# Gated convolution, linear recurrence, attention and feed-forward layers with modulated norms

A Trainium2 kernel in Tile, and a series of changes to it. Each change is traced through the code, then its result is given.

`add` collects weight units and a closure `fn` per step in the list `steps`; the closures are traced later in that order, while `runbg` slips queued work from `bg` between them as credit allows and `flush` empties the queue. Most matrix products run on the Tensor engine as three passes over high and low float32r parts (`mm3`), and the Scalar and Vector engines evacuate PSUM, apply activations and split the results. Working tiles of 128 x 512 share 67 slots of tag "a", and PSUM is divided between 3 banks of tag "mm" and 5 of tag "ax". The conditioning row `crow` passes through Silu once, and 72 `ada_step` products write one column of `mods` each, which `mods_done` turns into shifts and gains. Reads and writes of tiles are ordered as they are traced, and a slot returns after the last access to its tile.

## The inputs

The reference program's inputs, by name, type and shape:

~~~text
x: float32 [1, 512, 1024]
norm1_g: float32 [1, 1024]
w_in: float32 [1, 1024, 6656]
b_in: float32 [1, 6656]
conv_dw_w: float32 [1, 31, 1024]
conv_dw_b: float32 [1, 1024]
conv_ln_g: float32 [1, 1024]
conv_ln_b: float32 [1, 1024]
conv_w_out: float32 [1, 1024, 1024]
conv_b_out: float32 [1, 1024]
lru_conv_w: float32 [1, 4, 1280]
lru_conv_b: float32 [1, 1280]
lru_wa: float32 [1, 16, 80, 80]
lru_ba: float32 [1, 1280]
lru_wx: float32 [1, 16, 80, 80]
lru_bx: float32 [1, 1280]
lru_lambda: float32 [1, 1280]
lru_w_out: float32 [1, 1280, 1024]
w_mix_out: float32 [1, 1024, 1024]
norm2_g: float32 [1, 1024]
ffn_w1: float32 [1, 1024, 2816]
ffn_w3: float32 [1, 1024, 2816]
ffn_w2: float32 [1, 2816, 1024]
norm_f_g: float32 [1024]
c_2: float32 [1, 1024]
w_ada_2: float32 [1, 1024, 9216]
b_ada_2: float32 [1, 9216]
g_pre_2: float32 [1, 3, 1024]
g_post_2: float32 [1, 3, 1024]
w_gu1_2: float32 [1, 1024, 5632]
w_dn1_2: float32 [1, 2816, 1024]
w_gu2_2: float32 [1, 1024, 5632]
w_dn2_2: float32 [1, 2816, 1024]
w_in_2: float32 [1, 1024, 8224]
w_a2_2: float32 [1, 16, 512]
b_a_2: float32 [1, 512]
b_f_2: float32 [1, 16]
g_gla_2: float32 [1, 1024]
w_pa_2: float32 [1, 1024, 1024]
w_pb_2: float32 [1, 1024, 1024]
w_out_2: float32 [1, 1024, 1024]
~~~

## The kernel

This version passes the check below. Parts that the changes do not touch are left out, as marked.

~~~python
from collections import deque
from contextlib import ExitStack, nullcontext
import numpy as np
import concourse.bass as bass
import concourse.tile as tile
from concourse import mybir
from concourse.masks import make_identity
F32 = mybir.dt.float32
F32R = mybir.dt.float32r
BF16 = mybir.dt.bfloat16
U8 = mybir.dt.uint8
I32 = mybir.dt.int32
AF = mybir.ActivationFunctionType
ALU = mybir.AluOpType
AX = mybir.AxisListType
P = 128
T = 512
D = 1024
KT = D // P
NFF = 2816 // P
NRNN = 1280 // P
EPS = 1e-6
FULL = (0, T)
HALVES = ((0, T // 2), (T // 2, T))
_COLS = [
# ... lines 26 to 30 left out
COL = {}
# ... lines 32 to 35 left out
NCOL = _n
def lru_rows(m, k):
    return {m: (0, 0, 0), m - 1: (1, 0, 64), m + 1: (1, 64, 0)}[k]
def build(tc, I, O, dbg=None):
    nc = tc.nc
    ctx = ExitStack()
    PS = bass.MemoryType.PSUM
    cp = ctx.enter_context(tc.tile_pool(name="cp", bufs=1))
    wp = ctx.enter_context(tc.tile_pool(name="wp", bufs=1))
    sp = ctx.enter_context(tc.tile_pool(name="sp", bufs=1))
    ap = ctx.enter_context(tc.tile_pool(name="ap", bufs=1))
    pp = ctx.enter_context(tc.tile_pool(name="pp", bufs=1, space=PS))
    NA = 67
    NST, NHI, NLO = 5, 5, 5
    LA_D, LA_P = 4, 4
    NKEEP = {"w_mix_out": 3, "w_out": 3, "ffn_w2": 2}
# ... lines 52 to 55 left out
    def at(dt=F32, n="a"):
        return ap.tile([P, T], dt, tag="a", bufs=NA, name=nm(n))
    def small(w=4, n="s", dt=F32):
        return sp.tile([P, 8], dt, tag="s", bufs=24, name=nm(n))[:, :w]
    def pmm():
        return pp.tile([P, T], F32, tag="mm", bufs=3, name=nm("mm"))
    def pax():
        return pp.tile([P, T], F32, tag="ax", bufs=5, name=nm("ax"))
    act = nc.scalar.activation
    V = nc.vector
    G = nc.gpsimd
    mm = nc.tensor.matmul
    pcol = cp.tile([P, NCOL], F32, name="pcol")
    nc.scalar.dma_start(pcol, I["pcol"])
    def col(name, j=0, w=1):
        c = COL[name] + j
        return pcol[:, c:c + w]
    ident = cp.tile([P, P], F32, name="ident")
    make_identity(nc, ident)
    ones = cp.tile([P, P], F32, name="ones")
    G.memset(ones, 1.0)
    eps1 = cp.tile([P, 1], F32, name="eps1")
    G.memset(eps1, EPS)
    steps = []
    def add(units, fn, own=0.0, frac=1.0):
        us = sum(u[2] * u[3] / P * 0.647 * frac for u in units if u[0] == "w")
        steps.append((units, fn, us - own))
    def wunits(name, m, ktiles, cut):
        out, k = [], 0
        for c in cut:
            out.append(("w", I[name][m][:, k:k + c, :], c, P, (name, m, k)))
            k += c
        assert k == ktiles
        return out
    def split(src, hi, lo, eng=None):
        h = act(hi, src, AF.Copy)
        (eng or V).tensor_tensor(lo, src, hi, ALU.subtract)
        return h
    def mm3(out, whi, wlo, xh, xl, start, stop):
        mm(out, whi, xh, start=start, stop=False)
        mm(out, whi, xl, start=False, stop=False)
        mm(out, wlo, xh, start=False, stop=stop)
    def gemm(out, W, rhs, r=FULL, k0=0, K=None, M=P):
        K = len(rhs) if K is None else K
        k = k0
        for hi, lo, kc in W:
            for c in range(kc):
                h, l = rhs[k]
                mm3(out, hi[c][:, :M], lo[c][:, :M], h[:, r[0]:r[1]], l[:, r[0]:r[1]], k == 0, k == K - 1)
                k += 1
    bg = deque()
    credit = [0.0]
    NEXT = object()
    def later(us, fn):
        bg.append((us, fn))
    def runbg(us):
        credit[0] = min(credit[0] + us, 8.0)
        while bg and (bg[0] is NEXT or credit[0] >= 0.5 * bg[0][0]):
            it = bg.popleft()
            if it is NEXT:
                break
            credit[0] -= it[0]
            it[1]()
        if not bg:
            credit[0] = min(credit[0], 0.0)
    def flush(W=None):
        while bg:
            it = bg.popleft()
            if it is not NEXT:
                it[1]()
        credit[0] = 0.0
    deferred, now = [], [0]
    def defer(n, fn):
        deferred.append((now[0] + n, fn))
    def run_deferred(limit=None):
        due = [d for d in deferred if limit is None or d[0] <= limit]
        deferred[:] = [d for d in deferred if not (limit is None or d[0] <= limit)]
        for _, fn in due:
            fn()
    ones1 = ones[:, 0:1]
    def rstat(pc, accs, r):
        nt = (r[1] - r[0]) // P
        for i, acc in enumerate(accs):
            for j in range(nt):
                mm(pc[:, i * nt + j:i * nt + j + 1], acc[:, r[0] + P * j:r[0] + P * (j + 1)], ones1,
                   start=True, stop=True)
    def newton(y, t, a):
        V.tensor_tensor(t, y, y, ALU.mult)
        V.scalar_tensor_tensor(t, t, -0.5, a, ALU.mult, ALU.mult)
        V.scalar_tensor_tensor(y, t, 1.5, y, ALU.add, ALU.mult)
    def rsqrt(a, nt):
        y, t = small(nt), small(nt)
# ... lines 148 to 152 left out
    def bcast(y, nt):
        return bcast2(diag(y, nt), nt)
    def diag(y, nt):
        dg = at(n="dg").rearrange("p (n t) -> p n t", t=P)[:, :nt]
        V.tensor_tensor(dg, ident.unsqueeze(1).to_broadcast([P, nt, P]),
                        y.unsqueeze(2).to_broadcast([P, nt, P]), ALU.mult)
        return dg
    def bcast2(dg, nt):
        R = pax()
        mm(R[:, :nt * P], ones, dg.rearrange("p n t -> p (n t)"), start=True, stop=True)
        return R[:, :nt * P]
    def rms_diag(acc, r, scale=1.0 / D, seed=False):
        nt = (r[1] - r[0]) // P
        pc = pax()
        rstat(pc, [acc], r)
        a = small(nt)
        V.tensor_scalar(a, pc[:, :nt], scale, EPS, ALU.mult, ALU.add)
        if not seed:
            return diag(rsqrt(a, nt), nt)
        y, t = small(nt), small(nt)
        act(t, pc[:, :nt], AF.Sqrt, bias=eps1, scale=scale)
        V.reciprocal(y, t)
        newton(y, t, a)
        return diag(y, nt)
    def rms_rows(acc, r, scale=1.0 / D, seed=False):
        return bcast2(rms_diag(acc, r, scale, seed), (r[1] - r[0]) // P)
    def sumsq(acc, src, r, first, scale=1.0, eng=None):
        eng = eng or V
        if first:
            return act(acc[:, r[0]:r[1]], src, AF.Square, scale=scale)
        else:
            t = at(n="sq")
            s = act(t[:, r[0]:r[1]], src, AF.Square, scale=scale)
            eng.tensor_tensor(acc[:, r[0]:r[1]], acc[:, r[0]:r[1]], t[:, r[0]:r[1]], ALU.add)
            return s
    def pairs(n):
        return [(at(F32R, "hi"), at(F32R, "lo")) for _ in range(n)]
    def rs(t, r):
        return t[:, r[0]:r[1]]
    dcol = {}
    def derive(name, w, fn):
        t = cp.tile([P, w], F32, name="d_" + name)
        fn(t)
        dcol[name] = t
        return t
    def half(src, w):
        return lambda t: V.tensor_scalar(t, col(src, 0, w), 0.5, None, ALU.mult)
    def mk_brx(t):
        V.tensor_tensor(t, col("b_in", 16, 10), col("lru_conv_w", 0, 40).rearrange("p (j d) -> p j d", d=4)[:, :, 3],
                        ALU.mult)
        V.tensor_tensor(t, t, col("lru_conv_b", 0, 10), ALU.add)
    def mk_decay(t):
        lam = col("lru_lambda", 0, 10)
        e, w, w2, s = (cp.tile([P, 10], F32, name=nm("lam")) for _ in range(4))
        act(e, lam, AF.Abs)
# ... lines 208 to 221 left out
    def derive_all():
        derive("hb_in", 52, half("b_in", 52))
        derive("hdw", 8 * 31, half("conv_dw_w", 8 * 31))
        derive("hba", 10, half("lru_ba", 10))
        derive("hbx", 10, half("lru_bx", 10))
        derive("brx", 10, mk_brx)
        derive("ndec", 10, mk_decay)
        derive("pdec", 10, lambda t: G.tensor_scalar(t, dcol["ndec"], -1.0, None, ALU.mult))
    mods = cp.tile([P, 72], F32, name="mods")
    crow = cp.tile([P, D], F32, name="crow")
    gp = cp.tile([P, 24], F32, name="gp")
    gq = cp.tile([P, 24], F32, name="gq")
    gfp = cp.tile([P, 8], F32, name="gfp")
    ada = {"n": 0}
    def ada_step():
        n = ada["n"]
        if n >= 72:
            return
        ada["n"] += 1
        def fn(W):
            w = W[0][:, 0]
            if n == 0:
                with tc.issue_after(EV[0].ins):
                    act(crow, crow, AF.Silu)
            V.scalar_tensor_tensor(w, w, 1.0, crow, ALU.mult, ALU.mult, accum_out=mods[:, n:n + 1])
        add([("raw", I["w_ada"][n], 1, D)], fn, own=1.2)
    X = [at(n=f"x{m}") for m in range(KT)]
    H = {}
    def start(loads):
        loads(1)
# ... lines 252 to 257 left out
    def start_tiles():
        H["xg"] = pairs(KT)
        acc = at(n="acc")
        last = H["w0"]
        for m in range(KT):
            h, l = H["xg"][m]
            g = col("norm1_g", m)
            with tc.issue_after(last):
                act(h, X[m], AF.Copy, scale=g)
            V.scalar_tensor_tensor(l, X[m], g, h, ALU.mult, ALU.subtract)
            last = sumsq(acc, X[m], FULL, m == 0).ins
            H["sq", m] = last
        derive_all()
        R = rms_rows(acc, FULL)
        H["R"] = at(n="R")
        H["R_last"] = act(H["R"], R, AF.Copy).ins
    def behind(hold):
        return tc.issue_after(H["h_last"]) if hold else nullcontext()
    late = []
    def norm_h(m0):
        def fn(W):
            if m0 == 0:
                nc.gpsimd.dma_start(crow, I["c_2"].partition_broadcast(P))
                H["h"] = pairs(KT)
            ts = []
            for m in (m0, m0 + 1):
                t = at(n="ht")
                V.scalar_tensor_tensor(t, X[m], col("norm1_g", m), H["R"], ALU.mult, ALU.mult)
                act(H["h"][m][0], t, AF.Copy)
                ts.append(t)
            for m in (m0, m0 + 1):
                h, l = H["h"][m]
                H["h_last"] = V.tensor_tensor(l, ts[m - m0], h, ALU.subtract).ins
            if m0 + 2 == KT:
                for f in late:
                    f()
                late[:] = [None]
        return fn
    def raw_end(W):
        del H["xg"], H["R"]
    def raw_z(W, t):
        ps = pmm()
        gemm(ps, W, H["xg"])
        V.tensor_tensor(t, ps, H["R"], ALU.mult)
        return t
    def delay(acc, u, d, w, b, first=False):
        if d == 0:
            act(acc, u, AF.Identity, bias=b, scale=w)
        elif first:
            V.memset(acc[:, 0:d], 0.0)
            act(acc[:, d:], u[:, :T - d], AF.Copy, scale=w)
        else:
            V.scalar_tensor_tensor(acc[:, d:], u[:, :T - d], w, acc[:, d:], ALU.mult, ALU.add)
    CV = [None] * KT
    EV = [None]
    def glu_step(m, raw=False):
        st = {}
        def fa(W):
# ... lines 316 to 318 left out
            else:
                pa = pmm()
                gemm(pa, W, H["h"])
            EV[0] = act(st["a"], pa, AF.Identity, bias=col("b_in", m))
        def fg(W):
            u = at(n="th")
            if raw:
                pg = raw_z(W, u)
            else:
                pg = pmm()
                gemm(pg, W, H["h"])
            act(u, pg, AF.Tanh, bias=dcol["hb_in"][:, 8 + m:9 + m], scale=0.5)
            V.scalar_tensor_tensor(u, u, 1.0, st["a"], ALU.add, ALU.mult)
            cv = {}
            def taps(d0, d1):
                def f():
                    if d0 == 0:
                        cv["p"] = [pax(), pax()]
                    for d in range(d0, d1):
                        w = dcol["hdw"][:, m * 31 + 30 - d:m * 31 + 31 - d]
                        acc = cv["p"][d % 2]
                        delay(acc, u, d, w, col("conv_dw_b", m), first=d < 2)
                return f
            def total():
                CV[m] = at(n="cv")
                act(CV[m], cv["p"][0], AF.Copy)
                V.tensor_tensor(CV[m], CV[m], cv["p"][1], ALU.add)
            def convolve():
# ... lines 347 to 365 left out
    XB = [None] * NRNN
    XBP = [None] * NRNN
    XBN = [None] * NRNN
    def rx_step(j, raw=False):
        def fn(W):
            z, xb = at(n="rx"), at(n="xb")
            if raw:
                pz = raw_z(W, z)
                act(xb, pz, AF.Identity, bias=dcol["brx"][:, j:j + 1], scale=col("lru_conv_w", j * 4 + 3))
                EV[0] = act(z, pz, AF.Identity, bias=col("b_in", 16 + j))
                XB[j] = xb
                if late != [None]:
                    late.append(lambda: rest(z, xb, True))
                else:
                    rest(z, xb)
                return
            pz = pmm()
            gemm(pz, W, H["h"])
            act(z, pz, AF.Identity, bias=col("b_in", 16 + j))
            EV[0] = act(xb, pz, AF.Identity, bias=dcol["brx"][:, j:j + 1], scale=col("lru_conv_w", j * 4 + 3))
            XB[j] = xb
            rest(z, xb)
        def rest(z, xb, hold=False):
            with behind(hold):
                delay(xb, z, 1, col("lru_conv_w", j * 4 + 2), None)
# ... lines 391 to 410 left out
    GT = {}
    def gate_step(g, m):
        j = g * 5 + m
        def fn(W):
            (hi, lo, kc), = W
            for q, nmq in ((0, "hba"), (1, "hbx")):
                pg = pmm()
                mm3(pg, hi[2 * q], lo[2 * q], *XBP[j], True, False)
                mm3(pg, hi[2 * q + 1], lo[2 * q + 1], *XBN[j], False, True)
                th = at(n="gt")
                act(th, pg, AF.Tanh, bias=dcol[nmq][:, j:j + 1], scale=0.5)
                GT[q, j] = th
            r, ith = GT[0, j], GT[1, j]
            tt = at(n="tt")
            act(tt, r, AF.Tanh, bias=dcol["pdec"][:, j:j + 1], scale=dcol["pdec"][:, j:j + 1])
            act(r, r, AF.Exp, bias=dcol["ndec"][:, j:j + 1], scale=dcol["ndec"][:, j:j + 1])
            a2 = at(n="a2")
            GT[3, g] = act(a2, r, AF.Square)
            V.scalar_tensor_tensor(tt, a2, 1.0, tt, ALU.add, ALU.mult)
            V.scalar_tensor_tensor(XB[j], ith, 1.0, XB[j], ALU.add, ALU.mult)
            GT[2, j] = tt
        add([("w", I["lru_w"][j], 4, P)], fn, own=1.4)
    def scan_step(g):
        def fn(W):
            with tc.issue_after(EV[0].ins):
                for m in range(5):
                    j = g * 5 + m
                    act(GT[2, j], GT[2, j], AF.Sqrt, scale=0.25)
            for m in range(5):
                j = g * 5 + m
                V.tensor_tensor(XB[j], XB[j], GT[2, j], ALU.mult)
                V.tensor_tensor_scan(XB[j], GT[0, j], XB[j], 0.0, ALU.mult, ALU.add)
        add([], fn, own=9.4)
    HB = [None] * NRNN
    def rg_step(j):
        def fn(W):
            pz = pmm()
            gemm(pz, W, H["h"])
            ge = at(n="ge")
            EV[0] = act(ge, pz, AF.Gelu_apprx_tanh, bias=col("b_in", 26 + j))
            V.tensor_tensor(ge, ge, XB[j], ALU.mult)
            HB[j] = (at(F32R, "hbh"), at(F32R, "hbl"))
            split(ge, *HB[j])
        add(wunits("w_in", 26 + j, KT, [8]), fn, own=1.4)
    pool_steps = [0, 0]
    for it in ("g0 r0 r1 r2 r3 r4 g1 a0 r5 a1 g2 a2 r6 a3 g3 a4 r7 r8 s0 g4 r9 b0 g5 b1 g6 b2 g7 b3 b4 "
               "q0 q1 s1 q2 q3 q4 q5 q6 q7 q8 q9").split():
        n = int(it[1])
        if it in ("g0", "r0", "r1", "r2", "r3", "r4"):
            {"g": glu_step, "r": rx_step}[it[0]](n, raw=True)
            if it in ("r1", "r2", "r3"):
                for m in {"r1": (0, 2), "r2": (4,), "r3": (6,)}[it]:
                    add([], norm_h(m), own=2.9 + (12.0 if m == 6 else 0.0))
            if it == "r4":
                pool_steps[0] = len(steps)
                add([], raw_end)
            continue
        {"g": glu_step, "r": rx_step, "q": rg_step, "s": scan_step, "a": lambda m: gate_step(0, m),
         "b": lambda m: gate_step(1, m)}[it[0]](n)
    YB = [None] * KT
    def yb_step(m):
        st = {}
        def fz(W):
            pz = pmm()
            gemm(pz, W, H["h"])
            th = at(n="thb")
            act(th, pz, AF.Tanh, bias=dcol["hb_in"][:, 44 + m:45 + m], scale=0.5)
            st["th"] = th
        def fy(W):
            py = pmm()
            gemm(py, W, HB)
            V.scalar_tensor_tensor(st["th"], st["th"], 1.0, py, ALU.add, ALU.mult)
            YB[m] = st["th"]
        add(wunits("w_in", 44 + m, KT, [8]), fz)
        add(wunits("lru_w_out", m, NRNN, [5, 5]), fy, own=0.6)
        if m % 2:
            ada_step()
    U2 = []
    def ln_mean():
        pc = pax()
        rstat(pc, [H["cs"]], FULL)
        y = small(4)
        V.tensor_scalar(y, pc[:, :4], 1.0 / D, None, ALU.mult)
        H["mean"] = bcast(y, 4)
        H["lnv"] = at(n="lnv")
    def ln_var(m):
        V.tensor_tensor(CV[m], CV[m], H["mean"], ALU.subtract)
        sumsq(H["lnv"], CV[m], FULL, m == 0)
    def ln_rstd():
        H["lnr"] = rms_rows(H["lnv"], FULL)
    def ln_out(m):
        V.tensor_tensor(CV[m], CV[m], H["lnr"], ALU.mult)
        act(CV[m], CV[m], AF.Silu, bias=col("conv_ln_b", m), scale=col("conv_ln_g", m))
        U2.append((at(F32R, "u2h"), at(F32R, "u2l")))
        split(CV[m], *U2[m])
    def ln_push(W):
        later(0.9, ln_mean)
        for m in range(KT):
            later(1.4, lambda m=m: ln_var(m))
        later(3.0, ln_rstd)
        for m in range(KT):
            later(1.4, lambda m=m: ln_out(m))
    for m in range(KT):
        yb_step(m)
        if m == 0:
            add([], ln_push)
    M1, TA = [], [None] * KT
    def ga_step(m):
        def fn(W):
            pz = pmm()
            gemm(pz, W, H["h"])
            TA[m] = at(n="tha")
            act(TA[m], pz, AF.Tanh, bias=dcol["hb_in"][:, 36 + m:37 + m], scale=0.5)
        add(wunits("w_in", 36 + m, KT, [8]), fn)
        ada_step()
    def ya_step(m):
        def fn(W):
            py = pmm()
            gemm(py, W, U2)
            y = at(n="ya")
            act(y, py, AF.Identity, bias=col("conv_b_out", m))
            V.scalar_tensor_tensor(y, TA[m], 1.0, y, ALU.add, ALU.mult)
            V.tensor_tensor(y, y, YB[m], ALU.add)
            hi, lo = at(F32R, "m1h"), at(F32R, "m1l")
            act(hi, y, AF.Copy, scale=0.5)
            V.scalar_tensor_tensor(lo, y, 0.5, hi, ALU.mult, ALU.subtract)
            M1.append((hi, lo))
        add(wunits("conv_w_out", m, KT, [8]), fn, own=1.8)
        ada_step()
    pool_steps[1] = len(steps)
    front = [len(steps)]
    for m in range(KT):
        ga_step(m)
    ln_steps = pool_steps[1] - 20, len(steps)
    add([], flush)
    for m in range(KT):
        ya_step(m)
    def frac(r):
        return (r[1] - r[0]) / T
    def product(name, src, cuts, done, ms, r, own, back=False, between=None):
        st = {}
        K = sum(cuts)
        todo = []
        k0 = 0
        for c in cuts:
            todo += [(m, k0, c) for m in ms]
            k0 += c
        if back:
            todo.reverse()
        count = {m: 0 for m in ms}
        for m, k0, c in todo:
            count[m] += 1
            n = count[m]
            def fn(W, m=m, k0=k0, c=c, n=n):
                if n == 1:
                    st[m] = pmm()
                (hi, lo, _), = W
                for k in range(c):
                    h, l = src[k0 + k]
                    mm3(rs(st[m], r), hi[k], lo[k], rs(h, r), rs(l, r), n == 1 and k == 0,
                        n == len(cuts) and k == c - 1)
                if n == len(cuts):
                    done(rs(st[m], r), m, r)
            add([("w", I[name][m][:, k0:k0 + c, :], c, P, (name, m, k0))], fn, frac=frac(r),
                own=own if n == len(cuts) else 0.0)
            if between:
                between()
    edges = []
    def boundary(name, src, cuts, done, nfull, epi, first_half=None, between=None):
        for m in range(nfull):
            product(name, src, cuts, done, [m], FULL, 0.6, between=between)
        last = list(range(nfull, KT))
        product(name, src, cuts, done, last, HALVES[0], 0.34)
        e0 = len(steps)
        add([], lambda W: bg.extend(epi(HALVES[0])))
        product(name, src, cuts, done, last, HALVES[1], 0.34, back=True)
        add([], flush)
        add([], lambda W: bg.extend(epi(HALVES[1])))
        if first_half:
            first_half(HALVES[0])
        add([], flush)
        edges.append((e0, len(steps)))
    def acc_sumsq(key, src, m, r, scale=1.0):
        if key not in H:
            H[key] = at(n="acc")
            H[key, "seen"] = set()
        seen = H[key, "seen"]
        first = all(t not in seen for t in range(r[0], r[1], T // 2))
        seen.update(range(r[0], r[1], T // 2))
        sumsq(H[key], src, r, first, scale=scale)
    def mix_g(m):
        h, l = H["xg"][m]
        act(h, X[m], AF.Copy, scale=col("norm2_g", m))
        V.scalar_tensor_tensor(l, X[m], col("norm2_g", m), h, ALU.mult, ALU.subtract)
    def mix_steps():
        def done(ps, m, r):
            if m == 0:
                H["xg"] = pairs(KT)
            V.tensor_tensor(X[m], X[m], ps, ALU.add)
            mix_g(m)
            acc_sumsq("acc", X[m], m, FULL)
        for m in range(KT):
            product("w_mix_out", M1, [8], done, [m], FULL, 2.9)
            ada_step()
    def n2_rows(W):
        R = rms_rows(H["acc"], FULL)
        H["R"] = at(n="R")
        act(H["R"], R, AF.Copy)
        del H["acc"]
    def n2_tiles(m0):
        def f():
            if m0 == 0:
                H["h"] = M1
            for m in range(m0, m0 + 2):
                t = at(n="ht")
                V.scalar_tensor_tensor(t, X[m], col("norm2_g", m), H["R"], ALU.mult, ALU.mult)
                post_split(m, t, FULL)
        return f
    def n2_end(W):
        flush()
        del H["xg"], H["R"]
        SH[0] = lambda m: mods[:, m:m + 1]
    def ffn_raw(u, PF, j):
        st = {}
        ug, uu = u(j)
        def fg(W):
            pg = pmm()
            gemm(pg, W, H["xg"])
            s = st["s"] = at(n="fs")
            V.tensor_tensor(s, pg, H["R"], ALU.mult)
            act(s, s, AF.Silu)
        def fu(W):
            pu = pmm()
            gemm(pu, W, H["xg"])
            t = at(n="fu")
            V.tensor_tensor(t, pu, H["R"], ALU.mult)
            V.tensor_tensor(t, t, st["s"], ALU.mult)
            PF.append((at(F32R, "pfh"), at(F32R, "pfl")))
            split(t, *PF[j])
        add([ug], fg, own=0.7)
        add([uu], fu, own=2.1)
        ada_step()
    def normed(r, R, pre):
        def grp(m0):
            def f():
                ts = []
                for m in range(m0, m0 + 4):
                    t = at(n="ht")
                    pre(m, rs(t, r), R[0])
                    ts.append(t)
                for m in range(m0, m0 + 4):
                    post_split(m, rs(ts[m - m0], r), r)
            return f
        return [(3.3, grp(0)), (3.3, grp(4))]
    SH = [None]
    def post_split(m, t, r):
        h, l = H["h"][m]
        h, l = rs(h, r), rs(l, r)
        if SH[0] is None:
            split(t, h, l)
        else:
            sh = SH[0](m)
            act(h, t, AF.Identity, bias=sh)
            V.scalar_tensor_tensor(l, t, sh, h, ALU.add, ALU.subtract)
    CUT22 = [8, 7, 7]
    NH = 6
    NF = 4
    def ffn_pair(u, PF, j, r, back=False, between=None):
        st = {}
        def fin():
            s = rs(st["s"], r)
            V.tensor_tensor(s, s, rs(st["u"], r), ALU.mult)
            if j >= len(PF):
                PF.append((at(F32R, "pfh"), at(F32R, "pfl")))
            h, l = PF[j]
            split(s, rs(h, r), rs(l, r))
        def fg(W):
            pg = pmm()
            gemm(rs(pg, r), W, H["h"], r)
            st["s"] = at(n="fs")
            act(rs(st["s"], r), rs(pg, r), AF.Silu)
            if back:
                fin()
        def fu(W):
            st["u"] = pmm()
            gemm(rs(st["u"], r), W, H["h"], r)
            if not back:
                fin()
        ug, uu = u(j)
        two = [(ug, fg), (uu, fu)]
        for i, (w, f) in enumerate(two[::-1] if back else two):
            add([w], f, frac=frac(r), own=1.2 * frac(r) if i else 0.0)
            if between:
                between()
    def ffn_first(u, PF):
        def f(r):
            for j in range(NH):
                ffn_pair(u, PF, j, r) if r[0] == 0 else ffn_pair(u, PF, NH - 1 - j, r, True)
        return f
    def ffn_rest(u, PF, between=None):
        ffn_first(u, PF)(HALVES[1])
        for j in range(NH, NFF):
            ffn_pair(u, PF, j, FULL, between=between)
    PF1, PF2, PF3 = [], [], []
    u1 = lambda j: wunits("ffn_w1", j, KT, [8]) + wunits("ffn_w3", j, KT, [8])
    u2 = lambda j: wunits("w_gu1", j, KT, [8]) + wunits("w_gu1", NFF + j, KT, [8])
    u3 = lambda j: wunits("w_gu2", j, KT, [8]) + wunits("w_gu2", NFF + j, KT, [8])
    NR = 3
    mix_steps()
    add([], n2_rows)
    for j in range(NR):
        ffn_raw(u1, PF1, j)
        if j == 0:
            add([], lambda W: bg.extend((2.9, n2_tiles(m)) for m in range(0, KT, 2)))
    add([], n2_end)
    def ada_between():
        H["ada"] = H.get("ada", 0.0) + 0.85
        while H["ada"] >= 1.0:
            H["ada"] -= 1.0
            ada_step()
    for j in range(NR, NFF):
        ffn_pair(u1, PF1, j, FULL, between=ada_between)
    def mods_done(W):
        V.tensor_tensor(mods, mods, col("b_ada_2", 0, 72), ALU.add)
        for i in range(3):
            c = slice(8 * i, 8 * i + 8)
            V.scalar_tensor_tensor(gp[:, c], mods[:, 24 * i + 8:24 * i + 16], 1.0, col("g_pre_2", 8 * i, 8),
                                   ALU.add, ALU.mult)
            V.scalar_tensor_tensor(gq[:, c], mods[:, 24 * i + 16:24 * i + 24], 0.5 if i != 1 else 1.0,
                                   col("g_post_2", 8 * i, 8), ALU.mult, ALU.mult)
        V.tensor_tensor(gfp, gp[:, 0:8], col("norm_f_g", 0, 8), ALU.mult)
    def ffn1_done(ps, m, r):
        V.tensor_tensor(rs(X[m], r), rs(X[m], r), ps, ALU.add)
        acc_sumsq("acc", rs(X[m], r), m, r)
        acc_sumsq("acc2", rs(X[m], r), m, r, scale=col("norm_f_g", m))
    def nf_half(r):
        R, R1 = [None], [None]
        def f0():
            if r[0] == 0:
                H["h"] = PF1[:KT]
            nt = (r[1] - r[0]) // P
            pc = pax()
            rstat(pc, [H["acc"], H["acc2"]], r)
            a, b = small(nt), small(nt)
            V.tensor_scalar(a, pc[:, :nt], 1.0 / D, EPS, ALU.mult, ALU.add)
            r1 = rsqrt(a, nt)
            V.scalar_tensor_tensor(b, pc[:, nt:2 * nt], 1.0 / D, r1, ALU.mult, ALU.mult)
            V.tensor_tensor(b, b, r1, ALU.mult)
            V.tensor_scalar(b, b, EPS, None, ALU.add)
            r2 = rsqrt(b, nt)
            V.tensor_tensor(r2, r2, r1, ALU.mult)
            R[0] = bcast(r2, nt)
            R1[0] = bcast(r1, nt)
        def pre(m, t, R):
            V.scalar_tensor_tensor(t, rs(X[m], r), gfp[:, m:m + 1], R, ALU.mult, ALU.mult)
        def xs():
            for m in range(KT):
                V.scalar_tensor_tensor(rs(X[m], r), rs(X[m], r), col("norm_f_g", m), R1[0], ALU.mult, ALU.mult)
            if r[1] == T:
                del H["acc"], H["acc2"]
        return [(2.5, f0)] + normed(r, R, pre) + [(3.2, xs)]
    def ada_rest():
        ada_step()
        if ada["n"] == 72 and "end" not in ada:
            ada["end"] = True
            add([], mods_done)
    boundary("ffn_w2", PF1, CUT22, ffn1_done, NF, nf_half, ffn_first(u2, PF2), ada_rest)
# ... lines 778 to 785 left out
    def post_half(i, src, last=False):
        def epi(r):
            Y = H["Y"]
            Ry, R = [None], [None]
            nt = (r[1] - r[0]) // P
            def f0():
                Ry[0] = rms_diag(H["accy"], r, seed=last and r[1] == T)
            def upd(m0):
                def f():
                    for m in range(m0, m0 + 2):
                        y, x = rs(Y[m], r), rs(X[m], r)
                        V.tensor_tensor(y, y, Ry[0], ALU.mult)
                        V.tensor_tensor(x, x, y, ALU.add)
                        if last:
                            nc.sync.dma_start(O["out"][m][:, r[0]:r[1]], x)
                        else:
                            acc_sumsq("accx", x, m, r)
# ... lines 803 to 808 left out
            def f1():
                Ry[0] = bcast2(Ry[0], nt)
            def f3():
                R[0] = bcast2(R[0], nt)
            def pre(m, t, R):
                V.scalar_tensor_tensor(t, rs(X[m], r), gp[:, 8 * (i + 1) + m:8 * (i + 1) + m + 1], R,
                                       ALU.mult, ALU.mult)
            def end():
                if r[1] == T:
                    del H["accy"], H["Y"]
                    H.pop("accx", None)
# ... lines 820 to 825 left out
    HK, HV, HD = 128, 256, 64
    reset = cp.tile([P, T], U8, name="reset")
# ... lines 828 to 830 left out
    LEVELS = [64, 32, 16, 8, 4, 2, 1]
    lmask = cp.tile([P, 7, P], U8, name="lmask")
    maskb = cp.tile([P, P], BF16, name="maskb")
    identb = cp.tile([P, P], BF16, name="identb")
# ... lines 835 to 855 left out
    Q, K_, LA, S = [None] * 4, [None] * 4, [None] * 4, {}
    VA, VB, OA, OAP, RW = [[], []], [[], []], [], [], {}
    QH, KH, PR, PTT, OB = {}, {}, {}, {}, [None] * KT
    def small_half(r):
        def fn(W):
            ps = pmm()
            gemm(ps[0:48, r[0]:r[1]], W, H["h"], r, M=48)
            if "al" not in S:
                S["al"], S["fz"] = at(n="al"), at(n="fz")
            act(S["al"][0:16, r[0]:r[1]], ps[0:16, r[0]:r[1]], AF.Copy)
            act(S["fz"][32:48, r[0]:r[1]], ps[32:48, r[0]:r[1]], AF.Identity, bias=col("b_f_2")[32:48])
# ... lines 867 to 870 left out
    def fox_qk(h2, isq, r=FULL, row=True):
        def fn(W):
            ps = pmm()
            gemm(rs(ps, r), W, H["h"], r)
            for e in range(2):
                h = 2 * h2 + e
                L = QH if isq else KH
                if h not in L:
                    L[h] = (at(F32R, "qa" if isq else "ka"), at(F32R, "qb" if isq else "kb"))
                    if isq:
                        G.memset(L[h][0][HD:HD + 2].bitcast(F32), 1.0)
                a, b = (rs(t, r) for t in L[h])
                hi, lo = a[0:HD], b[HD:] if isq else b[0:HD]
                copy = b[0:HD] if isq else b[HD:]
                pe = ps[e * HD:(e + 1) * HD, r[0]:r[1]]
                if isq:
                    act(hi, pe, AF.Copy, scale=HD ** -0.5)
                    V.scalar_tensor_tensor(lo, pe, HD ** -0.5, hi, ALU.mult, ALU.subtract)
                else:
                    split(pe, hi, lo)
                act(copy, hi, AF.Copy)
                if not isq and row:
                    fox_row(h)
        add(wunits("w2fm", (16 if isq else 24) + h2, KT, [8]), fn, frac=frac(r), own=1.2 * frac(r))
    NPRE, NQA = 1, 3
# ... lines 896 to 905 left out
    def qa_step(j, isq, r=FULL):
        def fn(W):
            ps = pmm()
            gemm(rs(ps, r), W, H["h"], r)
            L = Q if isq else K_
            if L[j] is None:
                L[j] = at(n="qk")
            act(rs(L[j], r), rs(ps, r), AF.Copy, scale=HK ** -0.5 if isq else 1.0)
# ... lines 914 to 916 left out
    xd = ctx.enter_context(tc.tile_pool(name="xd", bufs=1, space=bass.MemoryType.DRAM)).tile([KT, P, T], F32, name="xd")
# ... lines 918 to 936 left out
    def forget(W):
# ... lines 938 to 940 left out
        F = at(n="F")
# ... lines 942 to 973 left out
    VST = {}
    def v_steps(g, dst, k0=0, k1=4, heads=False):
        st = VST.setdefault(g, {})
        for kp in range(k0, k1):
            def fn(W, kp=kp):
                if kp == 0:
                    st["ps"] = [pax() for _ in range(4)]
                (hi, lo, kc), = W
                for c in range(2):
                    k = 2 * kp + c
                    h, l = H["h"][k]
                    for t in range(4):
                        sl = slice(t * P, (t + 1) * P)
                        o = st["ps"][t]
                        mm(o, h[:, sl], hi[c], start=k == 0, stop=False)
                        mm(o, l[:, sl], hi[c], start=False, stop=False)
                        mm(o, h[:, sl], lo[c], start=False, stop=k == 7)
                if kp == 3:
                    for t in range(4):
                        dst.append((at(F32R, "vh"), at(F32R, "vl")))
                        if heads:
                            for i, v in enumerate(dst[t]):
                                v = v.rearrange("p (h q c) -> p h q c", q=2, c=HD)
                                z = st["ps"][t][:, i * T // 2:(i + 1) * T // 2].rearrange("p (h c) -> p h c", c=HD)
                                split(z, v[:, :, 0], v[:, :, 1])
                        else:
                            split(st["ps"][t], *dst[t])
            add([("w", I["w2v"][g, kp], 2, T)], fn, own=2.4 if kp == 3 else 0.0)
    def r_step(j):
        def fn(W):
            ps = pmm()
            gemm(ps, W, H["h"])
            w = at(n="rw")
            act(w, ps, AF.Tanh, scale=0.5)
            V.scalar_tensor_tensor(w, w, 1.0, ps, ALU.add, ALU.mult)
            RW[j] = w
        add(wunits("w2fm", 8 + j, KT, [8]), fn, own=0.6)
    ITAU = 1.0 / 16.0
    def gla_level(h, l):
        def f():
            m = LEVELS[l]
            b, q, k = LA[h], Q[h], K_[h]
            n = T // (2 * m)
            v = lambda t: t.rearrange("p (n c) -> p n c", c=2 * m)
            if l == 0:
                S["A", h] = at(n="A")
                G.memset(S["A", h], 0.0)
            E = at(n="E")
            bv, ev = v(b), v(E)
            ref = bv[:, :, m - 1:m].to_broadcast([P, n, m])
            V.tensor_tensor(ev[:, :, :m], ref, bv[:, :, :m], ALU.subtract)
            V.tensor_tensor(ev[:, :, m:], bv[:, :, m:], ref, ALU.subtract)
            act(E, E, AF.Exp, scale=ITAU)
            V.tensor_tensor(ev[:, :, :m], ev[:, :, :m], v(k)[:, :, :m], ALU.mult)
            V.tensor_tensor(ev[:, :, m:], ev[:, :, m:], v(q)[:, :, m:], ALU.mult)
            S["E", h, l] = E
        return f
    def gla_join(h, l):
        def f():
            m = LEVELS[l]
            E = S.pop(("E", h, l))
            ps = pax()
            for j in range(4):
                sl = slice(j * P, (j + 1) * P)
                mm(ps[:, sl], E[:, sl], E[:, sl], start=True, stop=True)
            A3, p3 = (t.rearrange("p (n t) -> p n t", t=P) for t in (S["A", h], ps))
            if m == 64:
                V.tensor_copy(A3[0:64, :, 64:], p3[0:64, :, 64:])
            else:
                V.copy_predicated(A3, lmask[:, l - 1].unsqueeze(1).to_broadcast([P, 4, P]), p3)
        return f
    def gla_diag(h):
        def f():
            ps = pax()
            for j in range(4):
                sl = slice(j * P, (j + 1) * P)
                mm(ps[:, sl], K_[h][:, sl], Q[h][:, sl], start=True, stop=True)
            A3, p3 = (t.rearrange("p (n t) -> p n t", t=P) for t in (S["A", h], ps))
            V.copy_predicated(A3, lmask[:, 6].unsqueeze(1).to_broadcast([P, 4, P]), p3)
        return f
    def gla_off(h):
        def f():
# ... lines 1056 to 1076 left out
            A = S.pop(("A", h))
# ... lines 1078 to 1085 left out
    def gla_out(h):
        def f():
            AT = S.pop(("AT", h))
            acc = at(n="acc")
            os = []
            for i in range(2):
                ps = pax()
                c = slice((h % 2) * HV + i * P, (h % 2) * HV + (i + 1) * P)
                for j in range(4):
                    vh, vl = VA[h // 2][j]
                    mm3(ps[:, j * P:], vh[:, c], vl[:, c], *AT[j], j == 0, j == 3)
                o = at(n="oa")
                act(o, ps, AF.Copy)
                sumsq(acc, ps, FULL, i == 0)
                os.append(o)
            S["o", h] = os, rms_diag(acc, FULL, 1.0 / HV)
        return f
    def gla_norm(h):
        def f():
            os, dg = S.pop(("o", h))
            R = bcast2(dg, 4)
            for i, o in enumerate(os):
                j = 2 * h + i
                V.scalar_tensor_tensor(o, o, col("g_gla_2", j), R, ALU.mult, ALU.mult)
                V.scalar_tensor_tensor(o, o, 0.5, RW.pop(j), ALU.mult, ALU.mult)
                OA.append(o)
        return f
    def oa_split(W):
        while OA:
            OAP.append((at(F32R, "oah"), at(F32R, "oal")))
            split(OA.pop(0), *OAP[-1])
    def push(fs):
        add([], lambda W: bg.extend(fs))
    def gla(h):
# ... lines 1120 to 1177 left out
        def fn(W):
            if n < 16:
                fox_scores(n)
            if 0 <= n - 2 < 16:
                fox_out(n - 2)
            if 0 <= n - 1 < 16:
                fox_trans(n - 1)
# ... lines 1185 to 1187 left out
        def fn(W):
            ps = pmm()
            gemm(ps, W, H["h"])
            TG[m] = at(n="mg")
            act(TG[m], ps, AF.Tanh, scale=0.5)
        add(wunits("w2fm", wj, KT, [8]), fn)
    def val_b(m):
        def fn(W):
            ps = pmm()
            gemm(ps, W, OB)
            V.scalar_tensor_tensor(TG[m], TG[m], 1.0, ps, ALU.add, ALU.mult)
            T2[m] = TG[m]
        add(wunits("w_pb", m, KT, [8]), fn, own=0.6)
    def val_a(m):
        def fn(W):
            ps = pmm()
            gemm(ps, W, OAP)
            y = TG[m]
            V.scalar_tensor_tensor(y, y, 1.0, ps, ALU.add, ALU.mult)
            V.tensor_tensor(y, y, T2[m], ALU.add)
            hi, lo = at(F32R, "mh"), at(F32R, "ml")
            act(hi, y, AF.Copy, scale=0.5)
            V.scalar_tensor_tensor(lo, y, 0.5, hi, ALU.mult, ALU.subtract)
            MG.append((hi, lo))
# ... lines 1212 to 1279 left out
    def dma_to(n):
        while pos["d"] < min(n, len(flat)):
            kind, src, kc, w = flat[pos["d"]][0][:4]
            st = wp.tile([P, 8 * P], F32, tag="st", bufs=NST, name=nm("st"))
# ... lines 1284 to 1294 left out
    def prep_next(step):
# ... lines 1296 to 1301 left out
        else:
# ... lines 1303 to 1310 left out
            else:
                hi = wp.tile([P, 8 * P], F32R, tag="whi", bufs=NHI, name=nm("whi"))
                lo = wp.tile([P, 8 * P], F32R, tag="wlo", bufs=NLO, name=nm("wlo"))
# ... lines 1314 to 1357 left out
def pack(inputs):
    f = {k: np.asarray(v) for k, v in inputs.items()}
    A = {}
# ... lines 1361 to 1413 left out
def kernel(**inputs):
# ... lines 1415 to 1418 left out
    I = {n: nc.dram_tensor(n, a.shape, mybir.dt.from_np(a.dtype), kind="ExternalInput").ap()
         for n, a in arrays.items()}
    out = nc.dram_tensor("out", (KT, P, T), F32, kind="ExternalOutput").ap()
# ... lines 1422 to 1427 left out
~~~

## The check

Each version is built for the chip and then run in the instruction-level simulator with its race detector on. The run must end, and the outputs must be finite and agree with the reference within bounds. A version can fail by a data race (a PSUM bank conflict among them), a semaphore race, a deadlock, NaN or inf, wrong values, a read of memory that it has not written, or a refusal by the build. The simulator fills memory that was never written with NaN and refuses most reads of bytes that still belong to an earlier tile. Tile gives a tile its slot at its first write; tiles of one tag take their slots in the order in which the code first writes them, while other ready work may be reordered; a deadlock over slots is found when the kernel is built.

## Change 1, to the kernel above

~~~diff
--- before.py
+++ after.py
@@ -293,8 +293,6 @@
                     f()
                 late[:] = [None]
         return fn
-    def raw_end(W):
-        del H["xg"], H["R"]
     def raw_z(W, t):
         ps = pmm()
         gemm(ps, W, H["xg"])
@@ -463,7 +461,6 @@
                     add([], norm_h(m), own=2.9 + (12.0 if m == 6 else 0.0))
             if it == "r4":
                 pool_steps[0] = len(steps)
-                add([], raw_end)
             continue
         {"g": glu_step, "r": rx_step, "q": rg_step, "s": scan_step, "a": lambda m: gate_step(0, m),
          "b": lambda m: gate_step(1, m)}[it[0]](n)
@@ -603,9 +600,8 @@
         act(h, X[m], AF.Copy, scale=col("norm2_g", m))
         V.scalar_tensor_tensor(l, X[m], col("norm2_g", m), h, ALU.mult, ALU.subtract)
     def mix_steps():
+        H["xg"] = pairs(KT)
         def done(ps, m, r):
-            if m == 0:
-                H["xg"] = pairs(KT)
             V.tensor_tensor(X[m], X[m], ps, ALU.add)
             mix_g(m)
             acc_sumsq("acc", X[m], m, FULL)
@@ -628,7 +624,6 @@
         return f
     def n2_end(W):
         flush()
-        del H["xg"], H["R"]
         SH[0] = lambda m: mods[:, m:m + 1]
     def ffn_raw(u, PF, j):
         st = {}
~~~

The change drops `raw_end` with its step and the deletes of `H["xg"]` and `H["R"]`, and allocates the mix phase's `H["xg"]` in the body of `mix_steps` instead of in `done`. Two things are to be checked: whether `raw_z`, `mix_g` and `ffn_raw` each find in `H["xg"]` the pairs meant for them, and whether the 67 slots of tag "a" suffice for the tiles live at once.

`add` only stores `fn`; the body of `mix_steps` runs while `steps` is built. `start(loads)` needs the loader over the finished list, so `start_tiles` runs afterwards and its `H["xg"] = pairs(KT)` replaces the pairs of `mix_steps`. `raw_z`, `mix_g` and `ffn_raw` all use the pairs of `start_tiles`. The values fit, but a slot returns only after the last access, so these 16 tiles stay live until `ffn_raw`.

When `r7` asks for `xb`, `X` holds 8 slots, `H["xg"]` 16, `H["h"]` 16, `XB` 7, and `GT[0, j]` and `GT[2, j]` of `a0` to `a4` 10: 57 of 67. `z`, the `XBP` and `XBN` pairs kept for `gate_step(1, m)` and the convolution tiles must share the other ten.

`scan_step(0)` would free `GT`, but its Sqrt stands behind `EV[0]`, the write of `xb` in `r8`, later in the tag's order. A `total` traced later needs a `cv` behind `xb`, so its `ax` banks stay held. In any order `yb_step(7)` would need 8 + 16 + 16 + 20 (`HB`) + 7 of `YB` = 67 beside the convolution's tiles. The build deadlocks.

Verdict: it deadlocks.

Result: the version deadlocked.

~~~text
DeadlockException: Deadlock detected!
Tile ax_267_1160 (needed by I-1162, InstMemset from kernel.py::305) is waiting for a slot of tag 'ax' of pool 'pp' (bufs=5); all of that tag's slots are held by ax_187_767, ax_188_768, ax_225_957, ax_226_958, ax_266_1159.
[cut]
~~~

## Change 2, to the kernel above

~~~diff
--- before.py
+++ after.py
@@ -293,8 +293,6 @@
                     f()
                 late[:] = [None]
         return fn
-    def raw_end(W):
-        del H["xg"], H["R"]
     def raw_z(W, t):
         ps = pmm()
         gemm(ps, W, H["xg"])
@@ -463,7 +461,6 @@
                     add([], norm_h(m), own=2.9 + (12.0 if m == 6 else 0.0))
             if it == "r4":
                 pool_steps[0] = len(steps)
-                add([], raw_end)
             continue
         {"g": glu_step, "r": rx_step, "q": rg_step, "s": scan_step, "a": lambda m: gate_step(0, m),
          "b": lambda m: gate_step(1, m)}[it[0]](n)
@@ -628,7 +625,6 @@
         return f
     def n2_end(W):
         flush()
-        del H["xg"], H["R"]
         SH[0] = lambda m: mods[:, m:m + 1]
     def ffn_raw(u, PF, j):
         st = {}
~~~

The change removes `raw_end`, the step that ran it, and the line in `n2_end` that deletes `H["xg"]` and `H["R"]`. Two things are to be checked: whether the tiles behind `H["xg"]` and `H["R"]` give their slots of tag "a" back in time for later tiles, and whether `pool_steps[0]` and the steps after it remain right with one step fewer in the list.

`del H["xg"], H["R"]` removes two dictionary entries and emits no instruction; a slot is released when all accesses to its tile are done. The last reader of the first 16 `xg` tiles and of the first `R` is `raw_z` in `r4`, since the steps from `g1` on call `gemm` with `H["h"]`. The 17 slots return there. In `yb_step(7)` `X` 8, `H["h"]` 16, `HB` 20 and `YB` 8 then hold 52 of 67 beside the convolution's tiles, just as in the kernel above, whose accesses are the same.

In the mix phase `done` binds 8 new pairs when `m == 0`, before `mix_g` writes them, and `n2_rows` binds a new `R` before `ffn_raw` reads it. Their last readers are the three `ffn_raw` pairs and the `n2_tiles` work that `flush` in `n2_end` empties, so nothing later keeps them.

`pool_steps[0] = len(steps)` is evaluated before the removed `add`, so its number is unchanged and now names the first step of `g1`. The removed step had no units and 0.0 of credit. `pool_steps[1]`, `ln_steps` and `edges` come from later values of `len(steps)` and shift with their steps.

Verdict: it passes the check.

Result: the version passed the check.

## Change 3, to the kernel above

~~~diff
--- before.py
+++ after.py
@@ -463,7 +463,6 @@
                     add([], norm_h(m), own=2.9 + (12.0 if m == 6 else 0.0))
             if it == "r4":
                 pool_steps[0] = len(steps)
-                add([], raw_end)
             continue
         {"g": glu_step, "r": rx_step, "q": rg_step, "s": scan_step, "a": lambda m: gate_step(0, m),
          "b": lambda m: gate_step(1, m)}[it[0]](n)
~~~

The change stops adding the `raw_end` step after `r4`, while the function itself and the delete in `n2_end` stay. Two things are to be checked: whether `pool_steps[0]` still marks a right position in `steps`, and whether the first `H["xg"]` and `H["R"]` tiles release their slots before the tag "a" runs short, although the names live on until `mix_steps` and `n2_rows` rebind them.

`pool_steps[0] = len(steps)` stands before the dropped `add([], raw_end)`, so it keeps its value and now points at the first step of `g1`. The dropped step had an empty unit list, which means no weight load and 0.0 of credit. Every later mark, `pool_steps[1]`, `front`, `ln_steps` and `edges`, is taken from `len(steps)` when it is reached, and so moves together with the steps it marks.

The names `H["xg"]` and `H["R"]` live on, yet a Python name holds no slot; the release depends on the accesses that were traced. After `raw_z` of `r4` no step up to `mix_steps` touches the 16 tiles of the first pairs or the first `R`, because `g1` and its successors read `H["h"]`. Those 17 slots are free when `yb_step(7)` needs `X` 8, `H["h"]` 16, `HB` 20 and `YB` 8, together 52 of 67 beside the convolution's tiles, just as in the kernel above, whose accesses are the same.

`done` rebinds `H["xg"]` at `m == 0` ahead of `mix_g`, and `n2_rows` rebinds `H["R"]` ahead of `ffn_raw`. Both keys therefore exist when `n2_end` deletes them, and each reader met tiles written for it.

Verdict: it passes the check.

Result: the version passed the check.

## Change 4, on top of change 2

~~~diff
--- before.py
+++ after.py
@@ -240,9 +240,6 @@
         ada["n"] += 1
         def fn(W):
             w = W[0][:, 0]
-            if n == 0:
-                with tc.issue_after(EV[0].ins):
-                    act(crow, crow, AF.Silu)
             V.scalar_tensor_tensor(w, w, 1.0, crow, ALU.mult, ALU.mult, accum_out=mods[:, n:n + 1])
         add([("raw", I["w_ada"][n], 1, D)], fn, own=1.2)
     X = [at(n=f"x{m}") for m in range(KT)]
@@ -497,7 +494,10 @@
         H["lnr"] = rms_rows(H["lnv"], FULL)
     def ln_out(m):
         V.tensor_tensor(CV[m], CV[m], H["lnr"], ALU.mult)
-        act(CV[m], CV[m], AF.Silu, bias=col("conv_ln_b", m), scale=col("conv_ln_g", m))
+        s = act(CV[m], CV[m], AF.Silu, bias=col("conv_ln_b", m), scale=col("conv_ln_g", m))
+        if m == 0:
+            with tc.issue_after(s.ins):
+                act(crow, crow, AF.Silu)
         U2.append((at(F32R, "u2h"), at(F32R, "u2l")))
         split(CV[m], *U2[m])
     def ln_push(W):
@@ -600,9 +600,8 @@
         act(h, X[m], AF.Copy, scale=col("norm2_g", m))
         V.scalar_tensor_tensor(l, X[m], col("norm2_g", m), h, ALU.mult, ALU.subtract)
     def mix_steps():
+        H["xg"] = pairs(KT)
         def done(ps, m, r):
-            if m == 0:
-                H["xg"] = pairs(KT)
             V.tensor_tensor(X[m], X[m], ps, ALU.add)
             mix_g(m)
             acc_sumsq("acc", X[m], m, FULL)
~~~

The change moves the Silu of `crow` from the first `ada_step` into `ln_out(0)`, and allocates the mix phase's `H["xg"]` in the body of `mix_steps`. Two things are to be checked: whether `H["xg"]` holds the intended, written pairs when `raw_z` and `ffn_raw` read it, and whether every `ada_step` product queued by `yb_step` and `ga_step` reads `crow` after its Silu.

The body of `mix_steps` runs while `steps` is built, and `start_tiles`, which belongs to the later run with its `loads`, rebinds `H["xg"]`. With no assignment left in `done`, `raw_z`, `mix_g` and `ffn_raw` all use the written pairs of `start_tiles`. Their 16 slots stay taken until `ffn_raw`.

The first `ada_step` follows `yb_step(1)`. Its two steps earn 5.18 + 5.87 = 11.05 of credit, against 0.9 + 8 x 1.4 + 3.0 = 15.1 queued ahead of `ln_out(0)`, so column 0 uses `crow` without Silu. That would spoil values in a run, but slots are settled earlier, at the build.

At `xb` of `r7`, `X` 8, `H["xg"]` 16, `H["h"]` 16, `XB` 7 and `GT` 10 hold 57 of 67 slots; `z`, the waiting `XBP` and `XBN` pairs and convolution tiles must share the other ten. `GT` is freed by `scan_step(0)`, whose Sqrt is behind `EV[0]`, the write of `xb` in `r8`, itself behind `r7`. A `total` traced later needs a `cv` behind it, so its `ax` banks stay held. In any order `yb_step(7)` would need 8 + 16 + 16 + 20 (`HB`) + 7 of `YB` = 67 beside the convolution's tiles: deadlock.

Verdict: it deadlocks.

Result: the version deadlocked.

~~~text
DeadlockException: Deadlock detected!
Tile ax_267_1160 (needed by I-1162, InstMemset from kernel.py::302) is waiting for a slot of tag 'ax' of pool 'pp' (bufs=5); all of that tag's slots are held by ax_187_767, ax_188_768, ax_225_957, ax_226_958, ax_266_1159.
[cut]
~~~

## Change 5, on top of change 2

~~~diff
--- before.py
+++ after.py
@@ -240,9 +240,6 @@
         ada["n"] += 1
         def fn(W):
             w = W[0][:, 0]
-            if n == 0:
-                with tc.issue_after(EV[0].ins):
-                    act(crow, crow, AF.Silu)
             V.scalar_tensor_tensor(w, w, 1.0, crow, ALU.mult, ALU.mult, accum_out=mods[:, n:n + 1])
         add([("raw", I["w_ada"][n], 1, D)], fn, own=1.2)
     X = [at(n=f"x{m}") for m in range(KT)]
@@ -497,7 +494,10 @@
         H["lnr"] = rms_rows(H["lnv"], FULL)
     def ln_out(m):
         V.tensor_tensor(CV[m], CV[m], H["lnr"], ALU.mult)
-        act(CV[m], CV[m], AF.Silu, bias=col("conv_ln_b", m), scale=col("conv_ln_g", m))
+        s = act(CV[m], CV[m], AF.Silu, bias=col("conv_ln_b", m), scale=col("conv_ln_g", m))
+        if m == 0:
+            with tc.issue_after(s.ins):
+                act(crow, crow, AF.Silu)
         U2.append((at(F32R, "u2h"), at(F32R, "u2l")))
         split(CV[m], *U2[m])
     def ln_push(W):
~~~

The change takes the Silu of `crow` out of the first `ada_step` and issues it in `ln_out(0)`, behind that function's own Silu. Two things are to be checked: whether each `ada_step` product queued by `yb_step` and `ga_step` is traced after the Silu of `crow`, and whether the `issue_after` edge to `s.ins` leaves an order that the Scalar engine can complete.

`yb_step` calls `ada_step` for odd `m`, so column 0 is traced right after `yb_step(1)`. `ln_push` runs after `yb_step(0)` and queues `ln_mean`, eight `ln_var` and `ln_rstd` ahead of `ln_out(0)`: 0.9 + 8 x 1.4 + 3.0 = 15.1. Between the two points `fz` earns 8 x 0.647 = 5.18 and `fy` earns 10 x 0.647 - 0.6 = 5.87, together 11.05. Credit from before is dropped when the queue is empty, and is owed to entries further ahead when it is not.

So the product of column 0 is traced while `crow` still holds the row that `norm_h(0)` loaded. The later Silu becomes a write after that read, and the ordering of reads and writes faithfully preserves the wrong value. `mods[:, 0:1]` is then computed from `c` in place of Silu of `c`.

The edge to `s.ins` adds no circle: `s` is traced just before on the same engine and does not depend on `crow`. The program ends without a race, but `SH[0](0)` adds a wrong shift, and the output values are wrong.

Verdict: it gives wrong values.

Result: the version gave wrong values.

~~~text
output 0 (1, 512, 1024): relative error 8.617e-02 (under 2e-2 is asked for); farthest at (0, 352, 486): -2.0449554920196533 for -4.270565986633301
~~~

## Change 6, to the kernel above

~~~diff
--- before.py
+++ after.py
@@ -500,7 +500,10 @@
         H["lnr"] = rms_rows(H["lnv"], FULL)
     def ln_out(m):
         V.tensor_tensor(CV[m], CV[m], H["lnr"], ALU.mult)
-        act(CV[m], CV[m], AF.Silu, bias=col("conv_ln_b", m), scale=col("conv_ln_g", m))
+        s = act(CV[m], CV[m], AF.Silu, bias=col("conv_ln_b", m), scale=col("conv_ln_g", m))
+        if m == 0:
+            with tc.issue_after(s.ins):
+                act(crow, crow, AF.Silu)
         U2.append((at(F32R, "u2h"), at(F32R, "u2l")))
         split(CV[m], *U2[m])
     def ln_push(W):
~~~

The change adds a Silu of `crow` in place to `ln_out(0)`, behind that function's own Silu, and leaves the one in the first `ada_step`. Two things are to be checked: whether the `issue_after` edge to `s.ins` fits with the other orderings on the Scalar engine, and whether every `ada_step` product reads a `crow` to which Silu has been applied exactly once.

`s` is the Silu of `CV[0]`, traced just before the new instruction on the same engine. The edge of `tc.issue_after(s.ins)` points back to an instruction that needs nothing from `crow`, so the Scalar engine has an order it can complete. The older Silu stands behind `EV[0].ins`, which is also traced before it. No circle arises here.

`crow` is written in place by both lines. The first `ada_step`, added after `yb_step(1)`, runs `act(crow, crow, AF.Silu)` because `n == 0`. `ln_out(0)` runs it again for `m == 0`. Both are traced before `ya_step(0)`, since `add([], flush)` empties `bg` in front of it, and the two writes of the same bytes are kept in sequence.

Up to that `flush`, `yb_step` adds 4 products and `ga_step` 8, so columns 12 to 71 come after it. These 60 columns are formed from Silu(Silu(c)) where Silu(c) is meant. `mods_done` puts most of them into `gp`, `gq` and `gfp`, which scale the later layers, so the output is finite and free of races but has wrong values.

Verdict: it gives wrong values.

Result: the version gave wrong values.

~~~text
output 0 (1, 512, 1024): relative error 1.325e-01 (under 2e-2 is asked for); farthest at (0, 398, 102): -5.181392669677734 for -9.377630233764648
~~~
